# The Scalar engine's placeholder step for the key-rotary weight slot in the weight-splitting pipeline

A Trainium2 kernel in raw Bass, reviewed for correctness before it was run.

## The reference

~~~python
import math
import jax, jax.numpy as jnp
from jax import lax
import numpy as np
D_MODEL = 1024
BATCH = 1
SEQ = 256
DEPTH = 2
N_META = 16
Q_BLOCK = 128
ROPE_THETA = 500000.0
RMS_EPS = 1e-6
MLA_HEADS = 8
MLA_NOPE = 64
MLA_ROPE = 32
MLA_V = 64
MLA_Q_RANK = 384
MLA_KV_RANK = 256
DIFF_HEADS = 4
DIFF_DH = 64
DIFF_ROPE = DIFF_DH // 4
D_FF = -(-(8 * D_MODEL) // (3 * 256)) * 256
COL_Q_LAT = MLA_Q_RANK
COL_KV_LAT = MLA_KV_RANK
COL_K_ROPE = MLA_ROPE
COL_DIFF_Q = DIFF_HEADS * 2 * DIFF_DH
COL_DIFF_K = DIFF_HEADS * 2 * DIFF_DH
COL_DIFF_V = DIFF_HEADS * 2 * DIFF_DH
COL_GATE_A = D_MODEL
COL_GATE_B = D_MODEL
IN_COLS = COL_Q_LAT + COL_KV_LAT + COL_K_ROPE + COL_DIFF_Q + COL_DIFF_K + COL_DIFF_V + COL_GATE_A + COL_GATE_B
SPLIT_POINTS = (
    COL_Q_LAT,
    COL_Q_LAT + COL_KV_LAT,
    COL_Q_LAT + COL_KV_LAT + COL_K_ROPE,
    COL_Q_LAT + COL_KV_LAT + COL_K_ROPE + COL_DIFF_Q,
    COL_Q_LAT + COL_KV_LAT + COL_K_ROPE + COL_DIFF_Q + COL_DIFF_K,
    COL_Q_LAT + COL_KV_LAT + COL_K_ROPE + COL_DIFF_Q + COL_DIFF_K + COL_DIFF_V,
    COL_Q_LAT + COL_KV_LAT + COL_K_ROPE + COL_DIFF_Q + COL_DIFF_K + COL_DIFF_V + COL_GATE_A,
)
kernel_name = "hybrid_mla_diffattn_gated_block"
def rms_norm(x, gain):
    xf = x.astype(jnp.float32)
    y = xf * lax.rsqrt(jnp.mean(xf * xf, axis=-1, keepdims=True) + RMS_EPS)
    return y.astype(x.dtype) * gain.astype(x.dtype)
def rope_tables(length, rot_dim, dtype):
    inv = ROPE_THETA ** (-jnp.arange(0, rot_dim, 2, dtype=jnp.float32) / rot_dim)
    ang = jnp.arange(length, dtype=jnp.float32)[:, None] * inv[None, :]
    return jnp.cos(ang).astype(dtype), jnp.sin(ang).astype(dtype)
def apply_rope(t, cos, sin):
    half = cos.shape[-1]
    c = cos[None, :, None, :]
    s = sin[None, :, None, :]
    t1, t2, rest = t[..., :half], t[..., half:2 * half], t[..., 2 * half:]
    return jnp.concatenate([t1 * c - t2 * s, t2 * c + t1 * s, rest], axis=-1)
def to_query_blocks(t):
    b, l, h, d = t.shape
    return t.reshape(b, l // Q_BLOCK, Q_BLOCK, h, d).transpose(1, 0, 3, 2, 4)
def from_query_blocks(t):
    nb, b, h, qb, d = t.shape
    return t.transpose(1, 0, 3, 2, 4).reshape(b, nb * qb, h * d)
def causal_probs(qb, k, start, scale):
    s = jnp.einsum('bhqd,bhkd->bhqk', qb, k).astype(jnp.float32) * scale
    qpos = start + jnp.arange(qb.shape[2])
    kpos = jnp.arange(k.shape[2])
    mask = kpos[None, :] <= qpos[:, None]
    s = jnp.where(mask[None, None], s, -jnp.inf)
    return jax.nn.softmax(s, axis=-1)
def causal_attention(q, k, v, scale):
    kt = k.transpose(0, 2, 1, 3)
    vt = v.transpose(0, 2, 1, 3)
    qblocks = to_query_blocks(q)
    starts = jnp.arange(qblocks.shape[0]) * Q_BLOCK
    def one_block(args):
        qb, start = args
        p = causal_probs(qb, kt, start, scale)
        return jnp.einsum('bhqk,bhkd->bhqd', p.astype(vt.dtype), vt)
    return from_query_blocks(lax.map(one_block, (qblocks, starts)))
def causal_diff_attention(q1, k1, q2, k2, v, lam, scale):
    k1t = k1.transpose(0, 2, 1, 3)
    k2t = k2.transpose(0, 2, 1, 3)
    vt = v.transpose(0, 2, 1, 3)
    q1b = to_query_blocks(q1)
    q2b = to_query_blocks(q2)
    starts = jnp.arange(q1b.shape[0]) * Q_BLOCK
    def one_block(args):
        qa, qc, start = args
        p = causal_probs(qa, k1t, start, scale) - lam * causal_probs(qc, k2t, start, scale)
        return jnp.einsum('bhqk,bhkd->bhqd', p.astype(vt.dtype), vt)
    out = lax.map(one_block, (q1b, q2b, starts))
    nb, b, h, qb, d = out.shape
    return out.transpose(1, 0, 3, 2, 4).reshape(b, nb * qb, h, d)
def setup_inputs(seed: int = 0) -> dict:
    key = jax.random.key(seed)
    ks = jax.random.split(key, 20)
    f32 = jnp.float32
    def w(k, shape, fan_in):
        return jax.random.normal(k, shape, f32) * (fan_in ** -0.5)
    def gain(k, shape):
        return 1.0 + 0.02 * jax.random.normal(k, shape, f32)
    return {
        "x": jax.random.normal(ks[0], (BATCH, SEQ, D_MODEL), f32),
        "meta_tokens": jax.random.normal(ks[1], (N_META, D_MODEL), f32),
        "norm_mix_pre": gain(ks[2], (DEPTH, D_MODEL)),
        "norm_mix_post": gain(ks[3], (DEPTH, D_MODEL)),
        "norm_ffn_pre": gain(ks[4], (DEPTH, D_MODEL)),
        "norm_ffn_post": gain(ks[5], (DEPTH, D_MODEL)),
        "w_in": w(ks[6], (DEPTH, D_MODEL, IN_COLS), D_MODEL),
        "mla_q_norm": gain(ks[7], (DEPTH, MLA_Q_RANK)),
        "mla_kv_norm": gain(ks[8], (DEPTH, MLA_KV_RANK)),
        "mla_w_uq": w(ks[9], (DEPTH, MLA_Q_RANK, MLA_HEADS * (MLA_NOPE + MLA_ROPE)), MLA_Q_RANK),
        "mla_w_ukv": w(ks[10], (DEPTH, MLA_KV_RANK, MLA_HEADS * (MLA_NOPE + MLA_V)), MLA_KV_RANK),
        "w_o_mla": w(ks[11], (DEPTH, MLA_HEADS * MLA_V, D_MODEL), MLA_HEADS * MLA_V),
        "diff_lambda": 0.1 * jax.random.normal(ks[12], (DEPTH, 4, DIFF_DH), f32),
        "diff_subln": gain(ks[13], (DEPTH, 2 * DIFF_DH)),
        "w_o_diff": w(ks[14], (DEPTH, DIFF_HEADS * 2 * DIFF_DH, D_MODEL), DIFF_HEADS * 2 * DIFF_DH),
        "w_out": w(ks[15], (DEPTH, D_MODEL, D_MODEL), D_MODEL),
        "w_gate_up": w(ks[16], (DEPTH, D_MODEL, 2 * D_FF), D_MODEL),
        "w_down": w(ks[17], (DEPTH, D_FF, D_MODEL), D_FF),
    }
def reference(x, meta_tokens, norm_mix_pre, norm_mix_post, norm_ffn_pre, norm_ffn_post,
              w_in, mla_q_norm, mla_kv_norm, mla_w_uq, mla_w_ukv, w_o_mla,
              diff_lambda, diff_subln, w_o_diff, w_out, w_gate_up, w_down):
    dt = x.dtype
    b, s, d = x.shape
    length = s + N_META
    l_pad = -(-length // Q_BLOCK) * Q_BLOCK
    meta = jnp.broadcast_to(meta_tokens.astype(dt)[None], (b, N_META, d))
    r = jnp.concatenate([meta, x, jnp.zeros((b, l_pad - length, d), dt)], axis=1)
    cos_mla, sin_mla = rope_tables(l_pad, MLA_ROPE, dt)
    cos_dif, sin_dif = rope_tables(l_pad, DIFF_ROPE, dt)
    mla_scale = 1.0 / math.sqrt(MLA_NOPE + MLA_ROPE)
    diff_scale = 1.0 / math.sqrt(DIFF_DH)
    for layer in range(DEPTH):
        h = rms_norm(r, norm_mix_pre[layer])
        proj = h @ w_in[layer].astype(dt)
        (q_lat, kv_lat, k_pe, dq, dk, dv, g_a, g_b) = jnp.split(proj, SPLIT_POINTS, axis=-1)
        c_q = rms_norm(q_lat, mla_q_norm[layer])
        qa = (c_q @ mla_w_uq[layer].astype(dt)).reshape(b, l_pad, MLA_HEADS, MLA_NOPE + MLA_ROPE)
        qa = jnp.concatenate([qa[..., :MLA_NOPE], apply_rope(qa[..., MLA_NOPE:], cos_mla, sin_mla)], axis=-1)
        c_kv = rms_norm(kv_lat, mla_kv_norm[layer])
        kva = (c_kv @ mla_w_ukv[layer].astype(dt)).reshape(b, l_pad, MLA_HEADS, MLA_NOPE + MLA_V)
        k_nope, va = kva[..., :MLA_NOPE], kva[..., MLA_NOPE:]
        k_rope = apply_rope(k_pe[:, :, None, :], cos_mla, sin_mla)
        ka = jnp.concatenate(
            [k_nope, jnp.broadcast_to(k_rope, (b, l_pad, MLA_HEADS, MLA_ROPE))], axis=-1)
        out_a = causal_attention(qa, ka, va, mla_scale) @ w_o_mla[layer].astype(dt)
        qd = apply_rope(dq.reshape(b, l_pad, DIFF_HEADS * 2, DIFF_DH), cos_dif, sin_dif)
        kd = apply_rope(dk.reshape(b, l_pad, DIFF_HEADS * 2, DIFF_DH), cos_dif, sin_dif)
        qd = qd.reshape(b, l_pad, DIFF_HEADS, 2, DIFF_DH)
        kd = kd.reshape(b, l_pad, DIFF_HEADS, 2, DIFF_DH)
        vd = dv.reshape(b, l_pad, DIFF_HEADS, 2 * DIFF_DH)
        lam_init = 0.8 - 0.6 * math.exp(-0.3 * layer)
        lp = diff_lambda[layer].astype(jnp.float32)
        lam = (jnp.exp(jnp.sum(lp[0] * lp[1])) - jnp.exp(jnp.sum(lp[2] * lp[3])) + lam_init)
        od = causal_diff_attention(qd[..., 0, :], kd[..., 0, :], qd[..., 1, :], kd[..., 1, :],
                                   vd, lam, diff_scale)
        od = rms_norm(od, diff_subln[layer]) * (1.0 - lam_init)
        out_b = od.reshape(b, l_pad, DIFF_HEADS * 2 * DIFF_DH) @ w_o_diff[layer].astype(dt)
        mix = (jax.nn.sigmoid(g_a) * out_a + jax.nn.sigmoid(g_b) * out_b) @ w_out[layer].astype(dt)
        r = r + rms_norm(mix, norm_mix_post[layer])
        h = rms_norm(r, norm_ffn_pre[layer])
        gu = h @ w_gate_up[layer].astype(dt)
        ff = (jax.nn.silu(gu[..., :D_FF]) * gu[..., D_FF:]) @ w_down[layer].astype(dt)
        r = r + rms_norm(ff, norm_ffn_post[layer])
    return r[:, N_META:N_META + s, :]
_drawn_inputs = setup_inputs
def setup_inputs(seed=0):
    import zlib
    import numpy as np
    out = dict(_drawn_inputs(seed))
    spreads = {}
    factors = {'norm_ffn_post': 3.379,
     'mla_q_norm': 8.0,
     'mla_kv_norm': 7.302,
     'diff_lambda': 8.0,
     'diff_subln': 7.788}
    for name, (base, spread) in spreads.items():
        noise = np.random.default_rng([zlib.crc32(name.encode()), seed]).standard_normal(out[name].shape)
        drawn = base * np.exp(spread * noise) if base else spread * noise
        out[name] = __import__('jax').numpy.asarray(drawn.astype(out[name].dtype))
    for name, factor in factors.items():
        out[name] = (out[name] * factor).astype(out[name].dtype)
    return out
~~~

## The kernel before

This version failed with a data race:

~~~text
RaceCondition: Single-core race (core 0)
WRITE(small_67) without proper synchronization with prior op WRITE(small_67) which is Activation instruction #3, but this WRITE is only synchronized with Activation instructions through #0.
Prior Instruction I-774 : ACT Activation wait:S[const_ready]>=1 out=[dt.float32@small_67_set+75:[[80, 128], [1, 1]]] in=[dt.float32@small_67_set:[[80, 128], [1, 1]], 0, 1, 0] func=ActivationFunctionType.Sqrt 
Current Instruction I-806 : ACT Activation wait:S[raw_in1]>=16 out=[dt.float32@small_67_set+75:[[80, 128], [1, 1]]] in=[dt.float32@small_67_set:[[80, 128], [1, 1]], 0, 1, 0] func=ActivationFunctionType.Copy  update:S[hi_ready]++1
~~~

Parts that the change does not touch are left out, as marked.

~~~python
import concourse.bass as bass
from concourse import mybir
from contextlib import ExitStack
import math
import numpy as np
P = 128
D_MODEL, SEQ, DEPTH, N_META = 1024, 256, 2, 16
TOK = SEQ + N_META
MLA_HEADS, NOPE, ROPE, MLA_V = 8, 64, 32, 64
Q_RANK, KV_RANK = 384, 256
DIFF_HEADS, DIFF_DH = 4, 64
DIFF_ROPE = DIFF_DH // 4
D_FF = -(-(8 * D_MODEL) // (3 * 256)) * 256
THETA, EPS = 500000.0, 1e-6
MLA_SCALE = 1.0 / math.sqrt(NOPE + ROPE)
DIFF_SCALE = 1.0 / math.sqrt(DIFF_DH)
LAM_INIT = [0.8 - 0.6 * math.exp(-0.3 * l) for l in range(DEPTH)]
MASKED = -1e30
KC = D_MODEL // P
QC, KVC = Q_RANK // P, KV_RANK // P
FC = D_FF // P
HW = NOPE + ROPE
DOWN_SPLIT = (6, 6, 5, 5)
HALF = D_MODEL // 2
TAIL = 8
SLOT = 8 * P
RING, RAW, AHEAD, BANKS = 8, 4, 6, 4
EXTRA = 2
HI_AHEAD = AHEAD + 1
CH = [(0, 16), (16, 144), (144, 272)]
KEYS = [(0, 128), (128, 256), (256, 272)]
B0, B1, A0, A1 = 0, 272, 272, 416
HEAD_SUMS = 448
E_COLS = A0 + 2 * P
T_A0, T_B0, T_A1, T_B1, T_B2 = 0, 128, 256, 272, 400
PT_COLS = 416
UNITS = DIFF_HEADS + MLA_HEADS
MAPS = 2 * DIFF_HEADS + MLA_HEADS
PRODUCTS = DIFF_HEADS + MLA_HEADS // 2
def first_map(u):
    return 2 * u if u < DIFF_HEADS else u + DIFF_HEADS
MOVED = range(DIFF_HEADS, UNITS - 2)
SENDS = 4
FETCHES = 2
# ... lines 45 to 56 left out
NORMS = 7
PRE_MIX, NQ, NKV, NDIFF, POST_MIX, PRE_FFN, POST_FFN = range(NORMS)
PE_ADDS = {POST_MIX, POST_FFN, NORMS + POST_MIX, NORMS + POST_FFN}
LAST_NORM = NORMS * DEPTH - 1
CHUNKS = {PRE_MIX: KC, NQ: QC, NKV: KVC, POST_MIX: KC, PRE_FFN: KC, POST_FFN: KC}
ENDS = {"lat": [1] * 6, "dq": [1] * 4, "dk": [1] * 4, "dv": [1] * 4, "uq": [2, 2, 2], "ukv": [4, 4],
        "gate": [1] * 16, "oa": [2] * 4, "ob": [2] * 4, "out": [1] * 8, "gu": [1] * (2 * FC),
        "down": [0, 0, 0, 1] * KC}
TURNS = [("uq", 0), ("dv", 0), ("uq", 1), ("dv", 1), ("uq", 2), ("dv", 2), ("ukv", 0), ("dv", 3), ("ukv", 1)]
O_DQ = Q_RANK + KV_RANK + ROPE
O_DK = O_DQ + DIFF_HEADS * 2 * DIFF_DH
O_DV = O_DK + DIFF_HEADS * 2 * DIFF_DH
O_G = O_DV + DIFF_HEADS * 2 * DIFF_DH
G_MIXPRE, G_MIXPOST, G_FFNPRE, G_FFNPOST, G_Q, G_KV, G_SUB = 0, 8, 16, 24, 32, 35, 37
GAINS = 38
GAIN_COLS = 80
FIRST = 4
X_PARTS = [(0, 1), (1, 2), (2, 4), (4, 6), (6, 8)]
X_OF = [0, 1, 2, 2, 3, 3, 4, 4]
PIECES = [(0, 1), (1, 2), (2, 3), (3, 4), (4, 6), (6, 8)]
C_ID, C_MASK, C_MASKM, C_COSD, C_SIND, C_COSM, C_SINM = 0, 128, 256, 512, 784, 1056, 1328
C_SEL = 1600
C_ALL = 1728
def ends_of(l, name):
    return [1] * (FC - TAIL) + [0] * TAIL if name == "down" and l == DEPTH - 1 else ENDS[name]
class Plan:
    def __init__(self):
# ... lines 84 to 120 left out
        for l in range(DEPTH):
            for k in range(NORMS):
                if k in CHUNKS and (l or k != PRE_MIX):
                    K = l * NORMS + k
# ... lines 125 to 132 left out
def build_trunk(nc: bass.Bass, xT, x_rows, first_weights, weights, lam_in, consts, gain_rows, out):
    f32, f32r, bf16 = mybir.dt.float32, mybir.dt.float32r, mybir.dt.bfloat16
    ALU, ACT, AX = mybir.AluOpType, mybir.ActivationFunctionType, mybir.AxisListType
    plan = Plan()
    ctx = ExitStack()
    with ctx:
# ... lines 139 to 146 left out
        (w_raw, w_hi, w_lo, x_sb, hh, hl, y, rstd_h, rstd_q, acc, sq, rc_d, rs_d, rc_q, rs_q,
         cst, identb, maskb, small, pm_room, tres), at = place(base, [
            ("w_raw", [P, RAW, SLOT], f32), ("w_hi", [P, RING, SLOT], f32r), ("w_lo", [P, RING, SLOT], f32r),
            ("x_sb", [P, GAIN_COLS + KC * TOK], f32), ("h_hi", [P, KC, TOK], f32r), ("h_lo", [P, KC, TOK], f32r),
# ... lines 151 to 154 left out
            ("cst", [P, C_ALL - 512 + 128], f32), ("identb", [P, P], bf16), ("maskb", [P, P], bf16),
            ("small", [P, 80], f32), ("pm_room", [P, 2, TOK], f32),
            ("tres", [P, TOK], f32)])
        (head_rstd,), _ = place(base + 4 * ((RAW + 2 * RING) * SLOT + GAIN_COLS + 4 * KC * TOK + 6 * TOK), [("head_rstd", [P, DIFF_HEADS * TOK], f32)])
        (e_second,), _ = place(base + 4 * ((RAW + 2 * RING) * SLOT + GAIN_COLS + 4 * KC * TOK + 2 * TOK), [("e_second", [P, 2, A1], f32)])
        assert _ <= base + 4 * ((RAW + 2 * RING) * SLOT + GAIN_COLS + 4 * KC * TOK + 6 * TOK)
        key_rotary_slots = [plan.slot[l, "lat", 5] for l in range(DEPTH)]
        kr_odd, kr_sum, kr_side = pm_room[0:2 * ROPE, 0, :], pm_room[64:96, 1, :], pm_room[64:96, 0, :]
        lat_tmp_at = at - 4 * 3 * TOK
# ... lines 164 to 187 left out
        moved = nc.dram_tensor("moved", (DEPTH * len(MOVED) * A1, P), f32).ap()
# ... lines 189 to 206 left out
        turn = nc.dram_tensor("turn", (4 * 64, 8 * 4 * 32), f32).ap()
# ... lines 208 to 210 left out
        stage = y[:, 0:2, 0:256]
        eps = small[:, 0:1]
        ones = small[:, 1:2]
        neglam = small[:, 2:4]
        lam_e = small[:, 4:8]
        std = [small[:, 8 + 4 * i:12 + 4 * i] for i in range(2)]
        rec = [small[:, 20 + 4 * i:24 + 4 * i] for i in range(2)]
        mx = [small[:, 56 + 4 * i:60 + 4 * i] for i in range(2)]
        sm = [small[:, 64 + 4 * i:68 + 4 * i] for i in range(2)]
        mxm = small[0:16, 40:56]
        lamp = small[:, 76:80]
        idle = small[:, 74:75]
        idle_act = small[:, 75:76]
        gsub = small[:, 72:74]
        pscale, nscale = small[:, 32:35], small[:, 36:38]
        eps_h = small[:, 28:31]
        o_sum = small[:, 8:12]
        x_sum = small[:, 56:59]
        o_bias, o_std, o_rec = small[:, 12:14], small[:, 14:16], small[:, 16:18]
        od_sq = b_t.rearrange("p a b -> p (a b)")
        head_part, head_std, head_rec = (pm_room[:, 0, 64 * i:64 * i + 34] for i in range(3))
        lam_raw = gates.rearrange("p a b -> p (a b)")[:, 12 * TOK:12 * TOK + 4 * DEPTH * DIFF_DH]
        ps = [ctx.enter_context(nc.psum_tensor(f"bank{i}", [P, 512], f32)) for i in range(8)]
        def sem(name):
            return ctx.enter_context(nc.semaphore(name))
        piece_in = [sem(f"piece_in{q}") for q in range(len(PIECES))]
        rows_in, row_squared = sem("rows_in"), sem("row_squared")
        piece_hi, piece_lo = sem("piece_hi"), sem("piece_lo")
        raw_in = [sem(f"raw_in{i}") for i in range(RAW)]
        x_in = [sem(f"x_in{q}") for q in range(5)]
        id_in, tables_in, mask_in, lam_loaded, out_done = (sem(n) for n in ("id_in", "tables_in", "mask_in", "lam_loaded", "out_done"))
        hi_ready, lo_ready = sem("hi_ready"), sem("lo_ready")
        pe_done, tile_free, act_free = sem("pe_done"), sem("tile_free"), sem("act_free")
        dve_step = sem("dve_step")
        warm_ready, const_ready, lam_ready, lam_exp = sem("warm_ready"), sem("const_ready"), sem("lam_ready"), sem("lam_exp")
        sq_ready, sq_added = sem("sq_ready"), sem("sq_added")
        norm_sum, norm_std, norm_rec, norm_bc, norm_ready = (sem(n) for n in ("norm_sum", "norm_std", "norm_rec", "norm_bc", "norm_ready"))
        r_ready, h_hi, h_lo = sem("r_ready"), sem("h_hi_ready"), sem("h_lo_ready")
        lat_ready_hi = sem("lat_hi_ready")
        rope_in, rope_done, kr_ready, kr_copied = sem("rope_in"), sem("rope_done"), sem("kr_ready"), sem("kr_copied")
        k_copied, q_placed = sem("k_copied"), sem("q_placed")
        v_ready, v_copied = sem("v_ready"), sem("v_copied")
        v_padded, probs_padded = sem("v_padded"), sem("probs_padded")
        meta_half, meta_scores, meta_shift, meta_exp = (sem(n) for n in ("meta_half", "meta_scores", "meta_shift", "meta_exp"))
        meta_probs, meta_pt, meta_copied, meta_placed = sem("meta_probs"), sem("meta_pt"), sem("meta_copied"), sem("meta_placed")
        probs_first = sem("probs_first")
        mask_ready = sem("mask_ready")
        probs_turned, probs_landed, edges_landed, edges_padded = (sem(n) for n in ("probs_turned", "probs_landed", "edges_landed", "edges_padded"))
        probs_sent = [sem(f"probs_sent{i}") for i in range(2)]
        scores_ready, negmax_ready, exp_ready, probs_ready = (sem(n) for n in ("scores_ready", "negmax_ready", "exp_ready", "probs_ready"))
        pt_ready, pt_copied, pv_ready, out_hi, out_copied = (sem(n) for n in ("pt_ready", "pt_copied", "pv_ready", "out_hi", "out_copied"))
        eps_ready = sem("eps_ready")
        od_summed = sem("od_summed")
        od_squared, od_ready, od_hi_ready, od_lo_ready = sem("od_squared"), sem("od_ready"), sem("od_hi_ready"), sem("od_lo_ready")
        sig_ready, mix_ready, mix_hi, mix_lo = sem("sig_ready"), sem("mix_ready"), sem("mix_hi"), sem("mix_lo")
        gain_rows_in, r_turned, r_tok_ready = sem("gain_rows_in"), sem("r_turned"), sem("r_tok_ready")
        r_sent = sem("r_sent")
        o_done, o_summed, o_biased, o_rooted, o_scaled, o_inverse, o_ready = (
            sem(n) for n in ("o_done", "o_summed", "o_biased", "o_rooted", "o_scaled", "o_inverse", "o_ready"))
        silu_done, ff_prod, ff_hi_ready, ff_lo_ready = sem("silu_done"), sem("ff_prod"), sem("ff_hi_ready"), sem("ff_lo_ready")
        block = ctx.enter_context(nc.Block())
        def piece_of(w, a, b):
            return w[:, FIRST * P * a:FIRST * P * b].rearrange("p (s c) -> p s c", s=FIRST)
        def key_rotary_weights(n):
            raw = w_raw[:, n % RAW, 0:KC * ROPE].rearrange("p (k c) -> p k c", k=KC)
            return raw, pm_room[:, 1, 0:KC * ROPE].rearrange("p (k c) -> p k c", k=KC)
        def bank_of(t):
            return plan.bank[t]
        def emptied(engine, t, more=0):
            by, count = plan.emptied[t]
            engine.wait_ge(act_free if by == "act" else tile_free, count + more)
        def head_blocks(l):
            return DIFF_HEADS * (TOK - T0(l)) // 32
        def maps_of(u):
            if u < DIFF_HEADS:
                return [(4, e_t[:, u % 2, :], 0), (5, e_second[:, u % 2, :], 2)]
            return [(4 + u % 2, e_t[:, u % 2, :], 0)]
        def probs_of(u):
            if u not in MOVED:
                return pt[:, u % 2, :]
            return pt_a[:, u % 2, :] if (u - MOVED[0]) // 2 == 1 else (pt_b0, pt_b1)[u % 2][:, :]
        def moved_rows(l, u):
            return moved[(moved_to(l, u) - 1) * A1:moved_to(l, u) * A1, :]
        def T0(l):
            return 0 if l < DEPTH - 1 else N_META
        def boundary_from(b):
            return N_META if b >= 2 * DEPTH - 1 else 0
        @block.sync
        def _(sp):
            def load(n, width, i=None, per=0):
                m = n if i is None else n + per * i
                if n >= FIRST + RAW:
                    sp.wait_ge(lo_ready, m - RAW + 1)
                src = weights[bass.ds(m * P, P), 0:width] if i is not None else weights[m * P:(m + 1) * P, 0:width]
                sp.dma_start(w_raw[:, n % RAW, 0:width], src).then_inc(raw_in[n % RAW], 16)
            for i, (a, b) in enumerate(PIECES):
                if a in (0, 1, 2, 4, 6):
                    q = X_OF[a]
                    xs = slice(GAIN_COLS + a * TOK if a else 0, GAIN_COLS + X_PARTS[q][1] * TOK)
                    sp.dma_start(x_sb[:, xs], xT[:, xs]).then_inc(x_in[q], 16)
                if i >= 2:
                    ws = slice(FIRST * P * a, FIRST * P * b)
                    sp.dma_start(w_first[:, ws], first_weights[:, ws]).then_inc(piece_in[i], 16)
            load(4, SLOT)
            load(5, SLOT)
            load(6, SLOT)
            sp.dma_start(x_tok[:, 1:3, :], x_rows[:, D_MODEL:].rearrange("p (c d) -> p c d", c=2)).then_inc(rows_in, 16)
            sp.dma_start(x_tok[0:N_META, 0, :], x_rows[0:N_META, 0:D_MODEL]).then_inc(rows_in, 16)
            load(7, SLOT)
            sp.dma_start(cst[:, 0:P], consts[:, 0:P]).then_inc(id_in, 16)
            sp.dma_start(cst[:, P:], consts[:, 512:C_ALL]).then_inc(tables_in, 16)
            sp.dma_start(stage, consts[:, P:512 + P].rearrange("p (a b) -> p a b", a=2)[:, :, 0:256]).then_inc(mask_in, 16)
            sp.dma_start(lam_raw, lam_in).then_inc(lam_loaded, 16)
            first = FIRST + RAW
            for l in range(DEPTH):
                d0 = plan.slot[l, "down", 0]
                end = d0 if l < DEPTH - 1 else plan.slots
                def send_probs(u):
                    sp.wait_ge(probs_turned, moved_to(l, u))
                    to = moved_rows(l, u).rearrange("(b k) q -> k b q", k=32)
                    for g in range(4):
                        sp.dma_start(to[:, :, 32 * g:32 * g + 32], e_second[32 * g:32 * g + 32, u % 2, :].rearrange("p (b q) -> p b q", q=32)).then_inc(probs_sent[u % 2], 16)
                def fetch_probs(u):
                    if u == MOVED[0]:
                        sp.wait_ge(edges_padded, l + 1)
                    if u >= MOVED[0] + 4:
                        sp.wait_ge(pv_ready, PRODUCTS * l + products_to(u - 4))
                    if moved_to(l, u) > 1:
                        sp.wait_ge(probs_landed, 16 * FETCHES * (moved_to(l, u) - 1))
                    sp.wait_ge(probs_sent[u % 2], 16 * SENDS * pair_moved_to(l, u))
                    p, rows = probs_of(u), moved_rows(l, u)
                    sp.dma_start(p[:, N_META + T_B0:].rearrange("p (c q) -> p c q", c=2)[:, :, 0:P], rows[B0:B0 + 2 * P, :].rearrange("(c k) q -> k c q", c=2)).then_inc(probs_landed, 16)
                    sp.dma_start(p[:, N_META + T_A0:N_META + T_A0 + P], rows[A0:A0 + P, :]).then_inc(probs_landed, 16)
                at = plan.slot[l, "gate", 14] + MOVED[0]
                whole = (at - first) // RING
                with sp.Fori(0, whole) as i:
                    for j in range(RING):
                        load(first + j, SLOT, i, RING)
                for n in range(first + whole * RING, at):
                    load(n, SLOT)
                for u in MOVED:
                    load(at + u - MOVED[0], SLOT)
                    send_probs(u)
                    if u > MOVED[0]:
                        fetch_probs(u - 1)
                fetch_probs(MOVED[-1])
                first = at + len(MOVED)
                whole = (end - first) // RING
                with sp.Fori(0, whole) as i:
                    for j in range(RING):
                        load(first + j, SLOT, i, RING)
                for n in range(first + whole * RING, end):
                    load(n, SLOT)
                if l < DEPTH - 1:
                    with sp.Fori(0, KC // 2) as i:
                        for j in range(RING):
                            load(d0 + j, DOWN_SPLIT[j % 4] * P, i, RING)
                    first = d0 + 4 * KC
            sp.wait_ge(pe_done, plan.tile_done[plan.tile[DEPTH - 1, "out", KC - 1]])
            sp.dma_start(gain_bc[:, :], gain_rows).then_inc(gain_rows_in, 16)
            for c in range(2):
                for n in range(2):
                    cols = slice(n * HALF, (n + 1) * HALF)
                    sp.wait_ge(o_ready, 2 * c + n + 1)
                    sp.dma_start(out[c * P:(c + 1) * P, cols], o_tok[:, c, cols]).then_inc(out_done, 16)
            sp.wait_ge(out_done, 16 * 4)
        @block.scalar
        def _(act):
            def split(n, i=None, per=0):
                if n >= plan.slots:
                    return
                u, v = (0, 0) if i is None else (per * i, 4 * per * i)
                act.wait_ge(raw_in[n % RAW], 16 * (n // RAW) + v)
                if n >= RING:
                    act.wait_ge(pe_done, plan.slot_done[n - RING] + u)
                if i is None and n in key_rotary_slots:
                    act.activation(idle_act, eps, ACT.Copy).then_inc(hi_ready, 1)
                    return
                act.activation(w_hi[:, n % RING, :], w_raw[:, n % RAW, :], ACT.Copy).then_inc(hi_ready, 1)
            def square(K, c, src, t0):
                if c == 0:
                    if K >= 3:
                        act.wait_ge(norm_sum, K - 2)
                    dst = acc[:, K % 2, t0:]
                else:
                    if plan.sq_free[K, c]:
                        how, value = plan.sq_free[K, c]
                        act.wait_ge(sq_added if how == "add" else norm_sum, value)
                    dst = sq[:, plan.sq_place[K, c], t0:]
                act.activation(dst, src, ACT.Square).then_inc(sq_ready, 1)
            def latent_root(K, bank, width, t0):
                act.wait_ge(norm_sum, K)
                if K >= 2:
                    act.wait_ge(norm_rec, K - 1)
                n = len(token_chunks(t0))
                for c in range(n):
                    mm = act.activation(std[K % 2][:, c:c + 1], ps[bank][:, c:c + 1], ACT.Sqrt, bias=eps_h[:, c + 3 - n:c + 4 - n], scale=1.0 / width)
                mm.then_inc(norm_std, 1)
            def latent_eps(K):
                act.wait_ge(norm_std, K + 1)
                act.activation(eps_h, std[K % 2][:, 0:len(CH)], ACT.Square, scale=math.sqrt(EPS)).then_inc(eps_ready, 1)
            def latent(l, i):
                c0 = T0(l) if i < QC else 0
                t, K = plan.tile[l, "lat", i], NORMS * l + (NQ if i < QC else NKV)
                act.wait_ge(pe_done, plan.tile_done[t])
                if l and i == 0:
                    act.wait_ge(pt_ready, turned_to(0, UNITS - 1))
                    act.wait_ge(probs_landed, 16 * FETCHES * moved_to(0, MOVED[-1]))
                square(K, i if i < QC else i - QC, ps[bank_of(t)][:, c0:TOK], c0)
                act.activation(lat_hi[:, i, c0:], ps[bank_of(t)][:, c0:TOK], ACT.Copy,
                               scale=gain[:, l, G_Q + i:G_Q + i + 1]).then_inc(lat_ready_hi, 1)
            def root(K, bank, width, t0, heads=1, col=0):
                act.wait_ge(norm_sum, K)
                if K >= 2:
                    act.wait_ge(norm_rec, K - 1)
                n = heads * len(token_chunks(t0))
                act.activation(std[K % 2][:, 0:n], ps[bank][:, col:col + n], ACT.Sqrt, bias=eps, scale=1.0 / width).then_inc(norm_std, 1)
            def boundary(b, K, g, l):
                t0 = boundary_from(b)
                for c in range(KC):
                    act.wait_ge(r_ready, KC * (b - 1) + c + 1)
                    act.activation(hh[:, c, t0:], r[:, c, t0:], ACT.Copy, scale=gain[:, l, g + c:g + c + 1]).then_inc(h_hi, 1)
                    square(K, c, r[:, c, t0:], t0)
            for i, (a, b) in enumerate(PIECES[0:2]):
                ws = slice(FIRST * P * a, FIRST * P * b)
                act.dma_start(w_first[:, ws], first_weights[:, ws]).then_inc(piece_in[i], 16)
            act.wait_ge(const_ready, 1)
            act.activation(idle_act, eps, ACT.Sqrt)
            def first_hi(*chunks):
                for c in chunks:
                    act.wait_ge(x_in[X_OF[c]], 16)
                    act.activation(hh[:, c, :], r[:, c, :], ACT.Copy, scale=gain[:, 0, G_MIXPRE + c:G_MIXPRE + c + 1]).then_inc(h_hi, 1)
            def piece_split(i):
                act.wait_ge(piece_in[i], 16)
                a, b = PIECES[i]
                ins = act.activation(w_hi[:, 0:FIRST, a * P:b * P], piece_of(w_first, a, b), ACT.Copy)
                if b == KC:
                    ins.then_inc(hi_ready, FIRST)
                else:
                    ins.then_inc(piece_hi, 1)
            first_hi(0)
            piece_split(0)
            first_hi(1)
            piece_split(1)
            first_hi(2)
            piece_split(2)
            first_hi(3)
            piece_split(3)
            first_hi(4, 5)
            piece_split(4)
            first_hi(6, 7)
            piece_split(5)
            split(FIRST)
            split(FIRST + 1)
            split(FIRST + 2)
            for i in range(4):
                latent(0, i)
            act.wait_ge(rows_in, 32)
            for c in (1, 0):
                n = CH[c][1] - CH[c][0]
                act.activation(x_sq[0:n, c, :], x_tok[0:n, c, :], ACT.Square, accum_out=x_sum[0:n, c:c + 1]).then_inc(row_squared, 1)
            split(FIRST + 3)
            act.wait_ge(row_squared, len(CH))
            act.activation(std[0][:, 0:len(CH)], x_sum, ACT.Sqrt, bias=eps, scale=1.0 / D_MODEL).then_inc(norm_std, 1)
            latent_eps(PRE_MIX)
            latent(0, 4)
            for l in range(DEPTH):
                t0, K0 = T0(l), NORMS * l
                S = lambda name, i=0: plan.slot[l, name, i]
                TL = lambda name, i=0: plan.tile[l, name, i]
                for i in range(6):
                    if l or i:
                        split(S("lat") + i + HI_AHEAD)
                    if l and i < 5:
                        latent(l, i)
                    if i == (5 if l else 3):
                        act.wait_ge(pe_done, plan.tile_done[TL("lat") + 5])
                        act.activation(kr_odd, ps[bank_of(TL("lat") + 5)][2 * ROPE:, 0:TOK], ACT.Copy).then_inc(kr_copied, 1)
                    if l and i == 4:
                        root(K0 + PRE_MIX, 7, D_MODEL, 0)
                        latent_eps(K0 + PRE_MIX)
                for i in range(4):
                    split(S("dq") + i + HI_AHEAD)
                latent_root(K0 + NQ, 7, Q_RANK, t0)
                latent_root(K0 + NKV, 6, KV_RANK, 0)
                act.wait_ge(rope_done, 4 * l + 1)
                act.activation(k_t[64:96, :, :], krope[64:96, None, :].to_broadcast([32, MLA_HEADS, TOK]), ACT.Copy).then_inc(kr_ready, 1)
                for n in range(S("dq") + 4, S("dk") + 4):
                    split(n + HI_AHEAD)
                for st, i in TURNS:
                    split(S(st, i) + HI_AHEAD)
                    if st == "uq" and i >= 1:
                        for j in (2 * i, 2 * i + 1):
                            t, h = TL("uq", j), 2 * j - 4
                            act.wait_ge(pe_done, plan.tile_done[t])
                            act.activation(q_t[0:NOPE, h, t0:], ps[bank_of(t)][0:NOPE, t0:TOK], ACT.Copy)
                            act.activation(q_t[0:NOPE, h + 1, t0:], ps[bank_of(t)][NOPE:, t0:TOK], ACT.Copy).then_inc(act_free, 1)
                    if st == "ukv":
                        for h in range(4 * i, 4 * i + 4):
                            emptied(act, TL("ukv", h))
                            act.activation(k_t[0:64, h, :], kv_t[0:64, h, :], ACT.Copy).then_inc(k_copied, 1)
                def v_evac(g):
                    act.wait_ge(v_ready, 3 * l + g + 1)
                    if g == 0:
                        act.wait_ge(v_padded, l + 1)
                    for c, (a, b) in enumerate(KEYS):
                        n = b - a
                        if g == 0:
                            act.activation(v_tok[0:n, c, 0:512], ps[4 + c][0:n, :], ACT.Copy).then_inc(v_copied, 1)
                        else:
                            act.activation(v_tok[0:n, c, 512 + 256 * (g - 1):768 + 256 * (g - 1)], ps[4 + c][0:n, 0:256], ACT.Copy).then_inc(v_copied, 1)
                def exps(u):
                    for m, (_, e, s) in enumerate(maps_of(u)):
                        act.wait_ge(negmax_ready, MAPS * l + first_map(u) + m + 1)
                        for part, (a, b) in enumerate(((B0, B1), (A0, A1))):
                            last = act.activation(e[:, a:b], e[:, a:b], ACT.Exp, bias=mx[u % 2][:, s + part:s + part + 1],
                                                  scale=-1.0, accum_out=sm[u % 2][:, s + part:s + part + 1])
                        last.then_inc(exp_ready, 1)
                def hi_out(u):
                    if not ends_product(u):
                        return
                    act.wait_ge(pv_ready, PRODUCTS * l + products_to(u))
                    if u < DIFF_HEADS:
                        act.activation(od[:, u, t0:], ps[7][:, t0:TOK], ACT.Copy).then_inc(out_copied, 1)
                        return
                    act.activation(am_hi[:, (u - DIFF_HEADS) // 2, t0:], ps[7][:, t0:TOK], ACT.Copy).then_inc(out_hi, 1)
                def fetch_edges(u):
                    if u == MOVED[0]:
                        act.wait_ge(edges_padded, l + 1)
                    if u >= MOVED[0] + 4:
                        act.wait_ge(pv_ready, PRODUCTS * l + products_to(u - 4))
                    if moved_to(l, u) > 1:
                        act.wait_ge(edges_landed, 16 * 2 * (moved_to(l, u) - 1))
                    act.wait_ge(probs_sent[u % 2], 16 * SENDS * pair_moved_to(l, u))
                    for at, row in ((T_A1, A0 + P), (T_B2, B0 + 2 * P)):
                        act.dma_start(probs_of(u)[0:16, N_META + at:N_META + at + 16], moved_rows(l, u)[row:row + 16, P - 16:]).then_inc(edges_landed, 16)
                def pt_evac(u):
                    if u in MOVED:
                        return
                    act.wait_ge(pt_ready, turned_to(l, u))
                    b = u % 2
                    act.activation(pt[:, b, N_META:], ps[6][:, 0:PT_COLS], ACT.Copy).then_inc(pt_copied, 1)
                for i in range(16):
                    u = i - 4
                    if u < 0:
                        split(S("gate") + i + HI_AHEAD)
                        if i < 3:
                            v_evac(i)
                            if i == 1:
                                act.wait_ge(rope_done, 4 * (l + 1))
                                for q in range(4):
                                    act.activation(q_t[64:96, q::4, t0:], q_rot[32 * q:32 * q + 32, :, t0:], ACT.Copy).then_inc(q_placed, 1)
                            if i == 1 and l == 0:
                                act.wait_ge(lam_ready, 1)
# ... lines 565 to 580 left out
                    if u == 0 and l == 0:
                        act.wait_ge(meta_pt, 1)
                        act.wait_ge(probs_padded, 1)
                        act.activation(ptm[0:16, :, :], ps[7][0:16, 256:256 + 16 * UNITS].rearrange("p (a b) -> p a b", a=UNITS), ACT.Copy).then_inc(meta_copied, 1)
                    if u == UNITS - 1:
                        act.activation(idle_act, eps, ACT.Sqrt)
                    if u == 5:
                        act.wait_ge(out_copied, PRODUCTS * l + DIFF_HEADS)
# ... lines 589 to 592 left out
                n = head_blocks(l)
                act.activation(head_std[:, 0:n], ps[6][:, HEAD_SUMS:HEAD_SUMS + n], ACT.Sqrt, bias=eps, scale=1.0 / (2 * DIFF_DH)).then_inc(norm_std, 1)
                hi_out(MOVED[-1])
                split(S("oa") + HI_AHEAD)
# ... lines 597 to 600 left out
                def heads_hi(a, b):
                    for d in range(a, b):
                        act.wait_ge(od_ready, DIFF_HEADS * l + d + 1)
                        act.activation(od_hi[:, d, t0:], od[:, d, t0:], ACT.Copy, scale=gsub[:, l:l + 1]).then_inc(od_hi_ready, 1)
                sigmoids(0)
                split(S("oa") + 1 + HI_AHEAD)
# ... lines 607 to 613 left out
                def square_tile(K, t, m):
                    if m == KC - 2:
                        act.activation(idle_act, eps, ACT.Sqrt)
                    if m < KC - 1:
                        emptied(act, t)
# ... lines 619 to 622 left out
                def mix_split(m):
                    act.wait_ge(mix_ready, KC * l + m + 1)
                    act.activation(hh[:, m, t0:], gates[:, 8 + m, t0:], ACT.Copy).then_inc(mix_hi, 1)
                split(S("ob") + HI_AHEAD)
                for i in range(4):
# ... lines 628 to 637 left out
                def pair(j, i=None, first=False):
# ... lines 639 to 642 left out
                    J = FC * l + j
# ... lines 644 to 651 left out
                def hi_ff(j, i=None):
# ... lines 653 to 655 left out
                    src = pbuf[:, j % 2, t0:] if i is None else pbuf[:, j % 2:j % 2 + 1, t0:]
                    act.activation(dst, src, ACT.Copy).then_inc(ff_hi_ready, 1)
                pair(0, first=True)
                pair(1)
# ... lines 660 to 663 left out
                TD, SD = TL("down"), S("down")
# ... lines 665 to 673 left out
            for k in range(FC):
# ... lines 675 to 678 left out
                elif 6 <= k < 14:
# ... lines 680 to 682 left out
                    act.dma_start(rows, tokens[b]).then_inc(r_tok_ready, 16)
            act.activation(idle_act, eps, ACT.Sqrt)
            for c in range(2):
                for n in range(2):
# ... lines 687 to 693 left out
        def _(pool):
# ... lines 695 to 715 left out
            for l in range(DEPTH):
# ... lines 717 to 759 left out
                def product(j, i=None):
                    o = 0 if i is None else RING * i
                    p = 0 if i is None else 4 * i
                    J = FC * l + j
# ... lines 764 to 777 left out
        def _(dve):
# ... lines 779 to 785 left out
            def split(n, i=None, per=0):
                if n >= plan.slots:
                    return
                u = 0 if i is None else per * i
                dve.wait_ge(hi_ready, n + 1 + u)
                if i is None and n in key_rotary_slots:
                    raw, scaled = key_rotary_weights(n)
                    gains = gain[:, key_rotary_slots.index(n), G_MIXPRE:G_MIXPRE + KC]
                    dve.tensor_tensor(scaled, raw, gains[:, :, None].to_broadcast([P, KC, ROPE]), ALU.mult).then_inc(lo_ready, 1)
                    return
# ... lines 796 to 842 left out
            dve.memset(x_sum, 0.0)
            dve.memset(eps, EPS).then_inc(const_ready, 1)
            dve.memset(ones, 1.0)
            dve.memset(identb[:, :], 0.0).then_inc(warm_ready, 1)
            def piece_split(i):
                a, b = PIECES[i]
                if b == KC:
                    dve.wait_ge(hi_ready, FIRST)
                else:
                    dve.wait_ge(piece_hi, i + 1)
# ... lines 853 to 897 left out
            for l in range(DEPTH):
                t0, K0 = T0(l), NORMS * l
                S = lambda name, i=0: plan.slot[l, name, i]
                TL = lambda name, i=0: plan.tile[l, name, i]
# ... lines 902 to 989 left out
                def negmax(u):
                    U = UNITS * l + u
# ... lines 992 to 1004 left out
                def probs(u):
                    M = MAPS * l + first_map(u)
# ... lines 1007 to 1078 left out
                K = K0 + NDIFF
# ... lines 1080 to 1128 left out
                def pair(j, i=None, first=False):
# ... lines 1130 to 1132 left out
                    J = FC * l + j
# ... lines 1134 to 1188 left out
        def _(pe):
# ... lines 1190 to 1230 left out
            def start_tiles(src):
                for i, (a, b) in enumerate(PIECES):
                    for k in range(a, b):
                        pe.wait_ge(h_hi, k + 1)
                        if b == KC:
                            pe.wait_ge(hi_ready, FIRST)
                        else:
                            pe.wait_ge(piece_hi, i + 1)
# ... lines 1239 to 1253 left out
            def key_rotary_tile(t, n):
                bank_free(t)
                scaled = key_rotary_weights(n)[1]
                for k in range(KC):
                    rows = slice(ROPE * (k % 4), ROPE * (k % 4 + 1))
# ... lines 1259 to 1302 left out
            for l in range(DEPTH):
                t0, K0 = T0(l), NORMS * l
                S = lambda name, i=0: plan.slot[l, name, i]
                TL = lambda name, i=0: plan.tile[l, name, i]
# ... lines 1307 to 1389 left out
                def scores(u):
                    U = UNITS * l + u
# ... lines 1392 to 1587 left out
def constants():
    c = np.zeros((P, C_ALL), np.float32)
    c[:, C_ID:C_ID + P] = np.eye(P)
    c[:, C_SEL:C_SEL + P] = np.tile(np.eye(32), (4, 4))
# ... lines 1592 to 1598 left out
def pack_weights(w_in, w_uq, w_ukv, w_oa, w_ob, w_out, w_gu, w_down):
# ... lines 1600 to 1609 left out
    for l in range(DEPTH):
        S = lambda name, i=0: plan.slot[l, name, i]
# ... lines 1612 to 1644 left out
def kernel(x, meta_tokens, norm_mix_pre, norm_mix_post, norm_ffn_pre, norm_ffn_post, w_in, mla_q_norm,
# ... lines 1646 to 1648 left out
    A = lambda a: np.asarray(a)
# ... lines 1650 to 1668 left out
    ins = [nc.dram_tensor(k, v.shape, f32, kind="ExternalInput").ap() for k, v in arrays.items()]
    out = nc.dram_tensor("out_tokens", (SEQ, D_MODEL), f32, kind="ExternalOutput").ap()
# ... lines 1671 to 1674 left out
~~~

## The change

The key-rotary weights go to the TensorEngine as gain-scaled fp32 prepared by the Vector engine, so the Scalar engine has no high part to make for that slot. It must still confirm that the raw weights have landed and advance `hi_ready` in slot order. The change does this with a one-column copy out of the slot's own raw weights into a private spare column of `small`, one column per layer. The placeholder therefore no longer shares the scratch column used to preload the activation table.

~~~diff
--- before.py
+++ after.py
@@ -383,9 +383,10 @@
                 act.wait_ge(raw_in[n % RAW], 16 * (n // RAW) + v)
                 if n >= RING:
                     act.wait_ge(pe_done, plan.slot_done[n - RING] + u)
                 if i is None and n in key_rotary_slots:
-                    act.activation(idle_act, eps, ACT.Copy).then_inc(hi_ready, 1)
+                    at = 38 + key_rotary_slots.index(n)
+                    act.activation(small[:, at:at + 1], key_rotary_weights(n)[0][:, 0, 0:1], ACT.Copy).then_inc(hi_ready, 1)
                     return
                 act.activation(w_hi[:, n % RING, :], w_raw[:, n % RAW, :], ACT.Copy).then_inc(hi_ready, 1)
             def square(K, c, src, t0):
                 if c == 0:
~~~

## The check

The check is the build for the chip, then a run in the instruction-level simulator with its race detector on. The run must end, and the outputs must be finite and agree with the reference within bounds. The ways it can end:

A. it passes
B. a data race: two accesses to the same memory (SBUF, PSUM or DRAM) that nothing orders, a PSUM bank conflict among them
C. a semaphore race: a wait that different increments can meet, or an increment or clear that is not ordered with a wait and can change what the wait sees
D. deadlock or hang: instructions wait on each other for ever, whether the build finds the cycle, the simulator stops, or the run times out
E. NaN or inf turns up in an output or on the way
F. wrong values: finite, but they differ from the reference by more than the check allows
G. a read of memory that was never written or still holds another tile's data, or an access out of bounds
H. the build refuses the kernel: no space, an operand or instruction that the hardware rules do not allow, or a check of the builder such as low-precision accumulation
I. the chip stops the program with an error

## The review, before the run

**The reported overlap.** The old placeholder wrote `idle_act`, `small[:, 75:76]`. The table preload `act.activation(idle_act, eps, ACT.Sqrt)` had written that column earlier on the same engine, and no wait lay between the two. The new destination is `small[:, at:at + 1]` with `at = 38 + key_rotary_slots.index(n)`, so column 38 in layer 0 and 39 in layer 1. Each column is written once, and the two placeholders cannot meet each other.

**Are columns 38 and 39 free?** The neighbouring named views are these:
- `pscale` holds 32–34 and `nscale` holds 36–37.
- `mxm` holds 40–55 on 16 partitions.
- `x_sum` and `mx` start at 56, and `sm` holds 64–71.
- `gsub` is 72–73, `idle` 74, `idle_act` 75 and `lamp` 76–79.
- Below, `std`, `rec`, `eps_h` and the `o_*` views end at 30.

Nothing named reaches 38 or 39. The visible memsets cover single views, not all of `small`. Safe on the visible code.

**The new read of `w_raw`.** Its writer is the SP load. The placeholder follows `act.wait_ge(raw_in[n % RAW], 16 * (n // RAW) + v)`. For layer 0, n = 5, so it waits for `raw_in[1]` ≥ 16. `load(5, SLOT)` is the first DMA on that semaphore, so the count is exact. The load is full width, so column 0 is initialised on all 128 partitions.

**Reuse of the raw slot.** The next load into this position is n = 9, which waits `lo_ready` ≥ 9 − 4 + 1 = 6. The sixth `lo_ready` comes from the DVE's key-rotary branch, which itself waits `hi_ready` ≥ 6. That count is reached only by this placeholder: 4 from the piece split, then slots 4 and 5. The chain ACT read → `hi_ready` → DVE → `lo_ready` → DMA is complete. Layer 1 uses the same chain.

**Counts.** The branch still makes exactly one `hi_ready` increment, so no downstream threshold moves. The order of waits is unchanged, so no new cycle can form. Layer 1's slot waits `pe_done` on `slot_done[n - RING]` as before.

**Shapes and names.** `raw` is `w_raw[:, n % RAW, 0:256]` seen as [128, 8, 32]. `[:, 0, 0:1]` is [128, 1], fp32 to fp32, starting at partition 0. `key_rotary_weights` is defined before the engine blocks. The local `at` is used only in this branch and disturbs no outer name. Copy is legal here, and its result is read by nobody, so numerics are untouched.

**The other `idle_act` writes.** The later preloads at `u == UNITS - 1`, in `square_tile` and at the end come after many `pe_done` and `pv_ready` waits that depend on later ACT work. Removing the placeholders from that column only takes away conflicts.

**Rest of the rotary path.** The old run stopped at slot 5, so later steps have not been proven. `scaled` lives in `pm_room[:, 1, 0:256]`, and `kr_sum` overlaps it at partitions 64–95. ACT copies `kr_odd` only after `pe_done` for lat tile 5, so the PE has read `scaled` by then. The code that writes `kr_sum` is not visible, but a wait on `kr_copied` would put it after that read. `kr_odd` uses row 0 and does not touch `scaled`.

**Least trusted place.** The branch needs `i is None`. Layer 1's slot is `SD + 37`, which the seven-slot lookahead reaches during layer 0's down stage. If that stage ran in a dynamic loop on DVE, the slot would take the ordinary split and `scaled` would hold old data. `square_tile` branches on a Python `m`, and `emptied` and `sq_place` use static tables. Both point to an unrolled stage, but those lines are not shown. The hidden PE tile and the quadrant summation carry the remaining risk.

Chances: A 0.64, B 0.13, C 0.03, D 0.04, E 0.02, F 0.08, G 0.03, H 0.02, I 0.01.

Forecast: A.

## The result

The version passed the check. It also gave the right result on a Trainium2 chip.

## Why

**What failed before.** The report names two writes of column 75 of `small`, both by the Scalar engine. The first is a Sqrt that waits on `const_ready`. This is the preload `act.activation(idle_act, eps, ACT.Sqrt)`. The second is a Copy that waits for `raw_in1` ≥ 16 and increments `hi_ready`. Slot 5 gives `raw_in[5 % 4]` and 16 × (5 // 4) = 16, so this is layer 0's key-rotary placeholder.

Several waits lie between the two, on `x_in`, `piece_in` and `raw_in`. Those semaphores are raised by DMAs that do not wait for the preload, so none shows that the preload finished. The report says the later write was synchronized "only … through #0", while the preload was #3.

**Why the new destination holds.** `at = 38 + key_rotary_slots.index(n)` gives column 38 for layer 0 and 39 for layer 1. `nscale` ends at 37 and `mxm` starts at 40. No view named in the printed code covers 38 or 39, so the printed code holds no other access for the write to conflict with. The margin is exact. A base of 37 would have written into `nscale`, and a base of 39 would have put layer 1's write into `mxm` on partitions 0–15. Neither was run.

**Why the new read holds.** The placeholder now reads `w_raw`, which the old one did not.
- Before it: `act.wait_ge(raw_in[n % RAW], 16 * (n // RAW) + v)` orders the read after the load. `load(5, SLOT)` is the first load on `raw_in[1]` and covers the whole slot, so the column read has been written.
- After it: load 9 reuses the same raw slot and waits for `lo_ready` ≥ 9 − 4 + 1 = 6. The Vector engine's step for slot 5 waits `dve.wait_ge(hi_ready, n + 1 + u)`, which is 6, and then increments `lo_ready`. The sixth `hi_ready` is the placeholder's own increment, after four from the piece split and one from slot 4.

So the chain runs from the Scalar read through `hi_ready`, the Vector engine and `lo_ready` to the DMA. Had the load waited on something that did not pass through `hi_ready`, the added read could have raced with it. That was not run.

**Why the placeholder is kept.** Its wait on `raw_in` also protects the Vector engine, whose shown rotary branch waits only on `hi_ready`. Its increment keeps the count after slot n at n + 1, which is what the Vector engine waits for. Without it, the Vector engine's wait for slot 5 would be met one slot late, by slot 6's increment. Not run.

**Numbers.** No printed line reads the new columns. The rotary weights still come from `dve.tensor_tensor(scaled, raw, gains…)`, which is unchanged. The pass, and the right result on the chip, agree with this.

**Layer 1.** Its rotary slot is 37 places after the first down slot: 32 down slots, then five latent ones. The lookahead of 7 reaches it during layer 0's down stage. The right outputs speak for the static branch being taken there on the Vector engine, which writes `scaled`. They do not show which branch the Scalar engine took, since no printed line reads what its placeholder writes.

**What is not settled.** Only two versions were run. A version with the new column that still read `eps` was not run, so the runs do not show whether the changed source was needed. By the report, the destination alone was the conflict. The unseen code is covered only by the pass and the chip run.

## On a chip

This version was also run on a Trainium2 chip and gave the right result, so nothing is open for that run; a single run does not show every timing of DMA arrival. The code limits that exposure: each `raw_in` semaphore serves one raw slot, and its next load waits on `lo_ready`, which matches the advice of one semaphore per in-flight slot in the Trainium skill, "DMA: Bandwidth & Descriptors".

## The review in hindsight

The forecast was right. The deciding step was the reuse chain: "The chain ACT read → `hi_ready` → DVE → `lo_ready` → DMA is complete." It recognised that the change adds a reader to a buffer that DMAs refill, and closed that with real counts (6 against 6). The column check, with 38 and 39 lying between `nscale` and `mxm`, closed the other half.

One statement is inaccurate: the review says of the old overlap that "no wait lay between the two". `first_hi`, `piece_split` and `split` all wait between them, on `x_in`, `piece_in` and `raw_in`. None of those semaphores depends on the preload having finished. The difference matters to a reader, because the presence of a wait is not what the detector asks for.

The doubt about layer 1's slot was fair, and the pass closed it. That guard was the same before the change.

## What to carry to other kernels

When a dummy instruction is moved to a new scratch location, check both ends: that no other view covers the new destination, and that every new source is held until the read is done. Two writes by the Scalar engine to a column nobody reads still count as a race when neither a wait that depends on the first one's completion nor an explicit drain lies between them; waits on unrelated DMAs do not help. If the dummy also carries a wait and an increment, keep both, since other engines may rely on them for landed data and for the count.
